# A change to a kernel

A Trainium2 kernel in Tile. Each change is traced through the code before it is run; then its result is given, and at the end why.

## The inputs

From the reference program:

~~~python
D_MODEL = 1024
BATCH = 1
SEQ = 256
DEPTH = 2
D_FF = 2752
HEAD_DIM = 64
HEAD_SLOTS = 16
NUM_BUCKETS = 32
T5_MAX_EXACT = 16
T5_MAX_DIST = 128
Q_BLOCK = 128
GATHER_Q_BLOCK = 32
RMS_EPS = 1e-6
NEG_INF = -1e30
MLA_HEADS = 8
MLA_NOPE = 64
MLA_ROPE = 32
MLA_V = 64
MLA_Q_LORA = 256
MLA_KV_LORA = 128
ROPE_THETA = 10000.0
NSA_HEADS = 8
NSA_GROUPS = 2
NSA_HPG = NSA_HEADS // NSA_GROUPS
NSA_CMP_LEN = 32
NSA_CMP_STRIDE = 16
NSA_CMP_HID = 256
NSA_SLC_BLOCK = 64
NSA_SLC_TOP = 8
NSA_WINDOW = 512
NSA_FORCED = 1e6
DIL_PAIRS = ((128, 1), (512, 4), (2048, 16))
DIL_HPG = 4
DIL_SLOTS = len(DIL_PAIRS) * DIL_HPG
MOBA_HEADS = 4
MOBA_BLOCK = 256
MOBA_TOP = 3
EV_SPLITS = (MLA_Q_LORA, MLA_KV_LORA, MLA_ROPE, NSA_HEADS * HEAD_DIM) + (NSA_GROUPS * HEAD_DIM,) * 6 + (3 * NSA_HEADS,)
EV_COLS = sum(EV_SPLITS)
EV_OUT = MLA_HEADS * MLA_V + NSA_HEADS * HEAD_DIM
OD_SPLITS = (DIL_SLOTS * HEAD_DIM,) * 3 + (MOBA_HEADS * HEAD_DIM,) * 3
OD_COLS = sum(OD_SPLITS)
def setup_inputs(seed: int = 0) -> dict:
    key = jax.random.key(seed)
    keys = iter(jax.random.split(key, 32))
    def nrm(shape, scale):
        return jax.random.normal(next(keys), shape, jnp.float32) * scale
    return {
        'x': nrm((BATCH, SEQ, D_MODEL), 1.0),
        'c': nrm((BATCH, D_MODEL), 1.0),
        't5_bias': nrm((NUM_BUCKETS, HEAD_SLOTS), 0.5),
        'ada_w': nrm((DEPTH, D_MODEL, 9 * D_MODEL), D_MODEL ** -0.5),
        'ada_b': nrm((DEPTH, 9 * D_MODEL), 0.02),
        'norm_g': 1.0 + nrm((DEPTH, 3, D_MODEL), 0.05),
        'ffn_w_in': nrm((DEPTH, 2, D_MODEL, 2 * D_FF), D_MODEL ** -0.5),
        'ffn_w_out': nrm((DEPTH, 2, D_FF, D_MODEL), D_FF ** -0.5),
        'ev_w_in': nrm((N_EVEN, D_MODEL, EV_COLS), D_MODEL ** -0.5),
        'ev_w_out': nrm((N_EVEN, EV_OUT, D_MODEL), EV_OUT ** -0.5),
        'mla_q_norm_g': 1.0 + nrm((N_EVEN, MLA_Q_LORA), 0.05),
        'mla_kv_norm_g': 1.0 + nrm((N_EVEN, MLA_KV_LORA), 0.05),
        'mla_w_uq': nrm((N_EVEN, MLA_Q_LORA, MLA_HEADS * (MLA_NOPE + MLA_ROPE)), MLA_Q_LORA ** -0.5),
        'mla_w_ukv': nrm((N_EVEN, MLA_KV_LORA, MLA_HEADS * (MLA_NOPE + MLA_V)), MLA_KV_LORA ** -0.5),
        'mla_qk_g': 1.0 + nrm((N_EVEN, 2, MLA_NOPE + MLA_ROPE), 0.05),
        'nsa_cmp_pe': nrm((N_EVEN, 2, NSA_CMP_LEN, HEAD_DIM), 0.1),
        'nsa_cmp_w1': nrm((N_EVEN, 2, NSA_CMP_LEN * HEAD_DIM, NSA_CMP_HID), (NSA_CMP_LEN * HEAD_DIM) ** -0.5),
        'nsa_cmp_w2': nrm((N_EVEN, 2, NSA_CMP_HID, HEAD_DIM), NSA_CMP_HID ** -0.5),
        'nsa_qk_g': 1.0 + nrm((N_EVEN, 2, HEAD_DIM), 0.05),
        'od_w_in': nrm((N_ODD, D_MODEL, OD_COLS), D_MODEL ** -0.5),
        'od_w_out': nrm((N_ODD, OD_OUT, D_MODEL), OD_OUT ** -0.5),
        'dil_qk_g': 1.0 + nrm((N_ODD, 2, HEAD_DIM), 0.05),
        'moba_qk_g': 1.0 + nrm((N_ODD, 2, HEAD_DIM), 0.05),
    }
def setup_inputs(seed=0):
    import zlib
    import numpy as np
    out = dict(_drawn_inputs(seed))
    spreads = {}
    factors = {'mla_q_norm_g': 8.0,
     'mla_kv_norm_g': 4.141,
     'mla_qk_g': 8.0,
     'nsa_cmp_pe': 4.83,
     'nsa_qk_g': 8.0,
     'dil_qk_g': 8.0,
     'moba_qk_g': 8.0}
    for name, (base, spread) in spreads.items():
        noise = np.random.default_rng([zlib.crc32(name.encode()), seed]).standard_normal(out[name].shape)
        drawn = base * np.exp(spread * noise) if base else spread * noise
        out[name] = jnp.asarray(drawn.astype(out[name].dtype))
    for name, factor in factors.items():
        out[name] = (out[name] * factor).astype(out[name].dtype)
    return out
~~~

## The kernel

This version passes the check below. Parts that the changes do not touch are left out, as marked.

~~~python
import math
from contextlib import ExitStack
import numpy as np
import concourse.bass as bass
import concourse.tile as tile
from concourse import mybir
from concourse._compat import with_exitstack
F32 = mybir.dt.float32
I32 = mybir.dt.int32
F32R = mybir.dt.float32r
AF = mybir.ActivationFunctionType
OP = mybir.AluOpType
AX = mybir.AxisListType
S = 256
# ... lines 15 to 36 left out
):
    nc = tc.nc
    V, A, G, T = nc.vector, nc.scalar, nc.gpsimd, nc.tensor
# ... lines 40 to 42 left out
    slots = ctx.enter_context(tc.tile_pool(name="slots", bufs=NS))
    hl = ctx.enter_context(tc.tile_pool(name="hl", bufs=HLN))
    keep = ctx.enter_context(tc.tile_pool(name="keep", bufs=1))
    small = ctx.enter_context(tc.tile_pool(name="small", bufs=4))
    psum = ctx.enter_context(tc.tile_pool(name="psum", bufs=4, space=bass.MemoryType.PSUM))
    dram = ctx.enter_context(tc.tile_pool(name="dram", bufs=1, space=bass.MemoryType.DRAM))
    ctx.enter_context(tc.manual_schedule())
    def acc():
        return psum.tile([128, 512], F32, tag="acc", name="acc")
    def wps():
        return psum.tile([128, 512], F32, tag="w", name="wps")
    jobs, tiles, done_flags = [], {}, []
# ... lines 55 to 61 left out
    live = []
    def pump():
        while nxt[0] < len(jobs):
# ... lines 65 to 74 left out
            t = slots.tile([128, SLOT], F32, name="slot")
# ... lines 76 to 102 left out
    def settle():
        while owed:
# ... lines 105 to 121 left out
        h = pool.tile([128, width], F32R, tag="H", name="H")
# ... lines 123 to 136 left out
    def piece(i):
        settle()
        while len(ready) <= i:
# ... lines 140 to 142 left out
    def pop(n=1, ahead=True):
# ... lines 144 to 146 left out
        while ahead and prep():
# ... lines 148 to 191 left out
                  lambda v: v.rearrange("p (k s c) -> p k s c", k=2, s=2), 128, 4 * n,
                  (h == 1 or u == 10) and kk + 2 == nk)
    def o_piece(f, u, ft):
        rows = 64 if (u, ft) == (10, 1) else 128
        add_piece(("o", f, u), lambda t: t[0:rows, 1024 * ft:1024 * ft + 1024], ident_dst, rows, 1024, ft == 1)
    def ffn_stream(f, ada, first=None):
        ada = list(ada)
        n = len(ada)
        share = [0, 1, 3, 5, 7, 8, 8] if first else [n * c // 5 for c in range(6)] + [n]
        phase[0] = f
        for c in range(6):
            for kh in range(4 if c < 5 else 2):
                if c == 0 and kh == 2 and first:
                    first()
                ab_job(f, c, kh)
            if c:
                o_job(f, 2 * c - 1)
            o_job(f, 2 * c)
            if f == 0 and c == 2:
                add_job("bias", lambda: write_bias())
            for a in ada[share[c]:share[c + 1]]:
                ada_job(*a)
        for u in range(11):
            if u == 0 and first:
                for uu in range(2):
                    for kp in range(2):
                        u_piece(f, uu, kp)
                for uu in range(2):
                    for kp in range(2, 4):
                        u_piece(f, uu, kp)
            elif not (u == 1 and first):
                for kp in range(4):
                    u_piece(f, u, kp)
            if 0 < u < 9:
                for ft in range(2):
                    o_piece(f, u - 1, ft)
        for u in range(8, 11):
            for ft in range(2):
                o_piece(f, u, ft)
    def norm_ada(n):
        i, b = divmod(n, 3)
        return [(i, 6 * b + s) for s in (0, 2, 1, 3)]
    def gate_ada(n):
        i, b = divmod(n, 3)
        return [(i, 6 * b + s) for s in (4, 5)]
# ... lines 237 to 247 stand in the diff
        m = (800, 920)[h]
        phase[0] = ("ev", -1)[h]
        for kh in range(4):
            add_job(("evi", h, kh), [(
                lambda t, m=m, d=d, n=n: t[:, 0:2 * m].rearrange("p (k c) -> p k c", k=2)[:, :, d:d + n],
                AP(ev_w_in, kh * 256 * 1720 + c, [[1720, 128], [128 * 1720, 2], [1, n]])) for d, c, n in EVC[h]])
            for k in range(2):
                add_piece(("evi", h, kh), lambda t, k=k, m=m: t[:, m * k:m * k + m], ident_dst, 128, m, k == 1)
            if (h, kh) in EVA:
                ada_job(*ev_ada.pop(0))
    add_job(("uq",), [
        (lambda t: t[:, 0:1536].rearrange("p (k c) -> p k c", k=2),
         AP(mla_w_uq, 0, [[768, 128], [128 * 768, 2], [1, 768]]))])
    add_job(("ukv",), [(lambda t: t[:, 0:1024], AP(mla_w_ukv, 0, [[1024, 128], [1, 1024]]))])
    for kv in range(2):
        for z in range(2):
            add_job(("w1", kv, z), [(
                lambda t: t[:, 0:2048].rearrange("p (k c) -> p k c", k=8),
                AP(nsa_cmp_w1, kv * 2048 * 256 + z * 1024 * 256, [[256, 128], [128 * 256, 8], [1, 256]]))])
    for a in ev_ada:
        ada_job(*a)
    for j in range(4):
        add_job(("evo", j), [(
            lambda t: t[:, 0:2048].rearrange("p (k c) -> p k c", k=2),
            AP(ev_w_out, 256 * j * D, [[D, 128], [128 * D, 2], [1, D]]))] if j < 2 else [(
                lambda t, g=g: t[64 * g:64 * g + 64, 0:2048].rearrange("p (k c) -> p k c", k=2),
                AP(ev_w_out, (512 + 256 * g + 128 * (j - 2)) * D, [[D, 64], [64 * D, 2], [1, D]])) for g in range(2)])
        for k in range(2):
            add_piece(("evo", j), lambda t, k=k: t[:, 1024 * k:1024 * k + 1024], ident_dst, 128, 1024, k == 1)
    ffn_stream(1, plan_ada["f1"])
    ffn_stream(2, plan_ada["f2"])
    od_ada = list(plan_ada["od"])
    for q in range(6):
        phase[0] = "od" if q < 2 else -1
        for kh in range(2):
            add_job(("odi", q, kh), [(
                lambda t: t[:, 0:2048].rearrange("p (k c) -> p k c", k=4),
                AP(od_w_in, kh * 512 * 3072 + (0, 1, 2, 4, 5, 3)[q] * 512, [[3072, 128], [128 * 3072, 4], [1, 512]]))])
            if q in (1, 3) and kh == 0:
                ada_job(*od_ada.pop(0))
            for k in range(2):
                add_piece(("odi", q, kh), lambda t, k=k: t[:, 1024 * k:1024 * k + 1024], ident_dst, 128, 1024, k == 1)
    for a in od_ada:
        ada_job(*a)
    for j in range(2):
# ... lines 293 to 297 left out
    ffn_stream(3, plan_ada["f3"])
# ... lines 299 to 369 left out
    def half_mean(v, m):
        V.tensor_scalar(v, v, 0.5 / m, 0.5 * EPS, op0=OP.mult, op1=OP.add)
    modS, modG, gates = {}, {}, {}
    def ada_steps(i, s, factor, eng):
        b, q = divmod(s, 6)
        n = 3 * i + b
        st = []
        first = n == 0 and q in (0, 2)
        def begin():
            st.append(small.tile([128, 512], F32, tag="ada", name="ada", bufs=3))
            if q >= 4:
                G.memset(st[0], 0.0)
                G.dma_start(st[0][0:1, :], AP(ada_b, i * 9 * D + s * 512, [[512, 1], [1, 512]]))
        def part(jh, js):
            if not st:
                begin()
            w = take(("ada", i, s, jh))[:, 0:2048].rearrange("p (j c) -> p j c", j=4)
            c4 = cact[:, 4 * jh:4 * jh + 4]
            a = st[0]
            if eng is V:
                for j in js:
                    if first and j == 3:
                        if jh == 0:
                            st.append(acc())
                        for c in range(4):
                            T.matmul(st[1][:, c:c + 1], lhsT=w[:, 3, 128 * c:128 * c + 128], rhs=c4[:, 3:4],
                                     start=jh == 0 and c == 0, stop=False, skip_group_check=True)
                    elif jh == 0 and j == 0 and q < 4:
                        V.tensor_scalar(a, w[:, j], c4[:, j:j + 1], None, op0=OP.mult)
                    else:
                        V.scalar_tensor_tensor(a, w[:, j], c4[:, j:j + 1], a, op0=OP.mult, op1=OP.add)
            else:
                G.tensor_tensor(w, w, c4[:, :, None].to_broadcast([128, 4, 512]), op=OP.mult)
                G.tensor_tensor(w[:, 0:2], w[:, 0:2], w[:, 2:4], op=OP.add)
                if jh == 0 and q < 4:
                    G.tensor_tensor(a, w[:, 0], w[:, 1], op=OP.add)
                else:
                    G.tensor_tensor(w[:, 0], w[:, 0], w[:, 1], op=OP.add)
                    G.tensor_tensor(a, a, w[:, 0], op=OP.add)
            if js[-1] == 3:
                done(("ada", i, s, jh))
        def finA():
            if q >= 4:
                st.extend(keep.tile([128, 512], F32R, tag="ytmp", name="ahl", bufs=2) for _ in range(2))
                A.activation(st[1], st[0], AF.Copy)
                owed.append(lambda: V.tensor_tensor(st[2], st[0], st[1].bitcast(F32), op=OP.subtract))
        def finB():
            settle()
            ps = st[1] if first else (acc if n == 0 and q < 4 else wps)()
            if q >= 4:
                if q == 4:
                    gates[n] = keep.tile([128, D], F32, tag="gate", name="gate", bufs=1)
                for z in range(2):
                    T.matmul(ps, lhsT=onesr, rhs=st[1 + z], start=z == 0, stop=z == 1)
                A.activation(gates[n][:, (q - 4) * 512:(q - 3) * 512], ps, AF.Copy, scale=factor)
                return
            for c in range(4):
                T.matmul(ps[:, c:c + 1], lhsT=st[0][:, 128 * c:128 * c + 128], rhs=ones,
                         start=c == 0 and not first, stop=c == 3, skip_group_check=True)
            bcol = vec[i][:, 4 * s:4 * s + 4]
            c0 = 4 * (q % 2)
            if q < 2:
                if n not in modS:
                    modS[n] = const.tile([128, 8], F32, name=f"modS{n}")
                V.tensor_tensor(modS[n][:, c0:c0 + 4], ps[:, 0:4], bcol, op=OP.add)
            else:
                if n not in modG:
                    modG[n] = const.tile([128, 8], F32, name=f"modG{n}")
                o = modG[n][:, c0:c0 + 4]
                V.scalar_tensor_tensor(o, ps[:, 0:4], 1.0, bcol, op0=OP.add, op1=OP.add)
                V.tensor_tensor(o, o, vec[2][:, 8 * n + c0:8 * n + c0 + 4], op=OP.mult)
        cut = ((0, 1), (2, 3)) if eng is V else ((0, 1, 2, 3),)
        return begin, [(("ada", i, s, jh), lambda jh=jh, js=js: part(jh, js)) for jh in range(2) for js in cut], finA, finB
    bgq, fins, tick = [], [], [0]
    TRE, TRF, TRO = 3, 4, 4
    SPL = (1, 0, 0)
    LB = nc.sync, nc.sync, nc.sync
    OF = (7, 8, 9, 10)
    TTJ = 5
    PRE = 1
    OG, FG, RG = 3, 4, 1
    C0, NT = 1, 3
# ... lines 452 to 457 stand in the diff
    def bg_fill(lst, eng=V):
        steps = [(3 * i + s // 6, ada_steps(i, s, 1.0 if (3 * i + s // 6) % 3 == 1 else 0.5, eng)) for i, s in lst]
        for z, (_, (_, parts, fa, fb)) in enumerate(steps):
            nb_ = steps[z + 1][1][0] if z + 1 < len(steps) and lst[z + 1][1] % 6 >= 4 else None
            def last(p=parts[-1][1], fa=fa, fb=fb, nb_=nb_, fbt=FBG if lst[z][1] % 6 >= 4 else FB):
                p()
                if nb_:
                    nb_()
                fins.append((tick[0] + 2, fa))
                fins.append((tick[0] + fbt, fb))
            for nm, p in parts[:-1]:
                bgq.append((index[nm], p))
            bgq.append((index[parts[-1][0]], last))
        if steps and lst[0][1] % 6 >= 4:
            steps[0][1][0]()
    def due(force=False):
        while fins and (force or fins[0][0] <= tick[0]):
            fins.pop(0)[1]()
    def bg(n=2):
        tick[0] += 1
        due()
        lim = index[pieces[npre[0]][0]] if npre[0] < len(pieces) else len(jobs)
        while bgq and n > 0 and bgq[0][0] < min(lim, nxt[0]):
            n -= 1
            bgq.pop(0)[1]()
    def bg_next():
        if len(fins) > 1:
            due(True)
        bgq.pop(0)[1]()
    def bg_flush():
        while bgq:
            bg_next()
        due(True)
    def xtile():
        return keep.tile([128, 1152], F32, tag="xn", name="xn", bufs=3)
    def norm_scale(t, v):
        r = small.tile([128, 1], F32, tag="nr", name="nr")
        rsqrt(r, v, 1)
        xn = xtile()[:, 0:D]
        V.tensor_scalar(xn, xs[t], r, None, op0=OP.mult)
        return xn
    def norm_turn(two, bank):
        pss = []
        for t, q, xn in two:
            pss.append(bank())
            for k in range(4):
                T.transpose(pss[-1][:, 128 * k:128 * k + 128], xn[:, (4 * q + k) * 128:(4 * q + k + 1) * 128], ident)
        return pss
    def norm_T(n, two, y, pss):
        yH, yL = y
        yts = []
        for z, ((t, q, _), ps) in enumerate(zip(two, pss)):
            yt = keep.tile([128, 4, 128], F32, tag="ytmp", name="ytmp", bufs=2)
            for k in range(4):
                kk = 4 * q + k
                src = ps[:, 128 * k:128 * k + 128]
                g, sh = modG[n][:, kk:kk + 1], modS[n][:, kk:kk + 1]
                if z == 0:
                    V.tensor_scalar(yt[:, k], src, g, sh, op0=OP.mult, op1=OP.add)
                else:
                    A.activation(yt[:, k], src, AF.Identity, bias=sh, scale=g)
            yts.append(yt)
        for yt, (t, q, _) in zip(yts, two):
            qs, tsl = slice(4 * q, 4 * q + 4), slice(128 * t, 128 * t + 128)
            A.activation(yH[:, t, qs], yt, AF.Copy)
# ... lines 523 to 547 left out
    class Block:
# ... lines 549 to 561 left out
        def tr(self, t, bank=wps):
# ... lines 563 to 567 left out
            norm_T(self.n + 1, two, self.y, norm_turn(two, bank))
# ... lines 569 to 585 left out
    def ffn(f, blk, ada, begin=None):
        n = (0, 2, 3, 5)[f]
        if not begin:
            bg_fill(ada)
        with (es0 if f == 0 else ExitStack()) as es:
# ... lines 591 to 594 left out
            if not begin:
                more()
            fp = fp0 if f == 0 else es.enter_context(tc.tile_pool(name=f"ffn{f}", bufs=2))
            st = {}
            o = None
            def mmU(ab, t, kp, m, h, l):
                yH, yL = blk.y
                for kk in range(2):
                    k = 2 * kp + kk
                    tsl = slice(128 * t, 128 * t + 128)
                    sl = slice(kk * 2 * m, (kk + 1) * 2 * m)
                    mm3(ab[:, 0:2 * m], yH[:, t, k], yL[:, t, k], h[:, sl], l[:, sl], k == 0, k == 7)
            def silu(u, ab, m, ts=(0, 1)):
                for t in ts:
                    s = fp.tile([128, 256], F32, tag="s", name="s", bufs=2)
                    A.activation(s[:, 0:m], ab[t][:, 0:m], AF.Silu)
                    gt = fp.tile([128, 256], F32, tag="g", name="g", bufs=4)
                    V.tensor_tensor(gt[:, 0:m], s[:, 0:m], ab[t][:, m:2 * m], op=OP.mult)
                    st[u, t] = gt
            def TT(u, ts, bank=wps):
                m = 256 if u < 10 else 192
                if ts[0] == 0:
                    st[u, "T"] = fp.tile([128, 2, 2, S], F32R, tag="gT", name="gT", bufs=3)
                gT = st[u, "T"]
                ps = bank()
                for ft in range(2):
                    mm = min(128, m - 128 * ft)
                    for t in ts:
                        T.transpose(ps[0:mm, 256 * ft + 128 * t:256 * ft + 128 * t + 128],
                                    st[u, t][:, 128 * ft:128 * ft + mm], ident)
                tsl = slice(128 * ts[0], 128 * ts[-1] + 128)
                if m == 256:
                    split_evac((gT[:, 0, :, tsl], gT[:, 1, :, tsl]),
                               ps.rearrange("p (f c) -> p f c", f=2)[:, :, tsl])
                else:
                    for ft, mm in ((0, 128), (1, 64)):
                        split_evac((gT[0:mm, 0, ft, tsl], gT[0:mm, 1, ft, tsl]),
                                   ps[0:mm, 256 * ft + 128 * ts[0]:256 * ft + 128 * ts[-1] + 128])
            def O(u, t, ft, h, l, qs=(0, 1)):
                mm = 64 if (u, ft) == (10, 1) else 128
                gT = st[u, "T"]
                tsl = slice(128 * t, 128 * t + 128)
                for q in qs:
                    sl = slice(512 * q, 512 * q + 512)
                    mm3(o[t][q], gT[0:mm, 0, ft, tsl], gT[0:mm, 1, ft, tsl], h[0:mm, sl], l[0:mm, sl],
                        u == 0 and ft == 0, u == 10 and ft == 1)
            def step():
                pop()
                bg(1)
            if begin:
                abs_ = begin(mmU)
                bg_fill(ada)
                for u in range(2):
                    silu(u, abs_[u], 256)
                late_setup()
            else:
                abs_ = [[wps(), wps()] for _ in range(2)]
                blk.res(1, AHF)
                for j in range(HLN + XN):
                    mmU(abs_[j // 4][0], 0, j % 4, 256, *piece(j))
                    if j == TRF:
                        piece(HLN + XN - 1)
                        blk.tr(1, acc)
                silu(0, abs_[0], 256, (0,))
                for j in range(HLN + XN):
                    mmU(abs_[j // 4][1], 1, j % 4, 256, *piece(0))
                    pop()
                    if j == 3:
                        silu(0, abs_[0], 256, (1,))
                    if j == TTJ:
                        TT(0, (0, 1), acc)
                for j in range(HLN + XN, 8):
                    for t in range(2):
                        mmU(abs_[1][t], t, j % 4, 256, *piece(0))
                    step()
                silu(1, abs_[1], 256)
            o = [[acc(), acc()] for _ in range(2)]
            if begin:
                TT(0, (0, 1))
            for ft in range(2):
                for t in range(2):
                    O(0, t, ft, *piece(0))
                step()
            for u in range(2, 11):
                m = 256 if u < 10 else 192
                ab = [wps(), wps()]
                for kp in range(4):
                    for t in range(2):
                        mmU(ab[t], t, kp, m, *piece(0))
                    if kp == 0:
                        TT(u - 1, (0, 1))
                    step()
                silu(u, ab, m)
                if u == 10:
                    bg_flush()
                    break
                if begin and u == 8:
                    setup_cm.__exit__(None, None, None)
                    more()
# ... lines 694 to 726 left out
    def attention(ap, units, stile, lag, fill=lambda i: None):
        n = len(units)
        nbmax = max(len(u["br"]) for u in units)
        st = {}
        def s0(i):
            u = units[i]
            st[i] = []
            for qT, kT, _, _ in u["br"]:
                ps = wps()
                T.matmul(ps[:, 0:128], lhsT=qT[:, 0:128], rhs=kT[:, 0:128], start=True, stop=True)
                T.matmul(ps[:, 128:384], lhsT=qT[:, 128:256], rhs=kT[:, 0:256], start=True, stop=True)
                st[i].append(ps)
        def logits(i):
# ... lines 740 to 742 left out
            for b, (_, _, M, _) in enumerate(u["br"]):
                ps = st[i][b]
# ... lines 745 to 752 left out
            st[i] = (s, nm)
        def exps(i):
            s, nm = st[i]
# ... lines 756 to 760 left out
            st[i] = (s, den)
        def scale(i):
            u = units[i]
            nb = len(u["br"])
            p, den = st[i]
# ... lines 766 to 778 left out
        def turns(i):
            p, _ = st[i]
            pss = []
            for b in range(len(units[i]["br"])):
                ps = acc()
# ... lines 784 to 786 left out
            st[i] = pss
        def out_of(i):
            pt = ap.tile([128, nbmax, 384], F32, tag="PT", name="PT", bufs=2)
            for b, ps in enumerate(st[i]):
# ... lines 791 to 794 left out
            st[i] = pt
        def s3(i):
            pair = [(units[j], st.pop(j), j % 2) for j in (i - 1, i)]
            o = acc()
            first = True
            if "extra" in units[i]:
                units[i]["extra"](o)
                first = False
            for b in range(nbmax):
                for z in range(2):
                    for u, pt, hp in pair:
# ... lines 806 to 809 left out
                        T.matmul(o[64 * hp:64 * hp + 64, 128 * z:256], lhsT=v[z], rhs=pt[:, b, 256 * z:256 + 128 * z],
                                 start=first and b == 0 and z == 0, stop=b == nb - 1 and z == 1,
                                 skip_group_check=True)
            st["o"] = (units[i]["dst"], o)
        def s4():
            if "o" in st:
                d, o = st.pop("o")
# ... lines 817 to 842 left out
    def out_proj(oT, nj, n):
        o = [[acc(), acc()] for _ in range(2)]
# ... lines 845 to 852 left out
            for t in range(2):
                mm(t, j, *piece(0))
            pop()
        for t in range(2):
            for j in range(HLN - 1):
                split[0] = G if t and j < OG else V
                mm(t, nj - HLN + j, *piece(0 if t else j))
                if t:
                    pop()
            for q in range(2):
                mm(t, nj - 1, *piece(0 if t else HLN - 1), qr=(q,))
            split[0] = V
            if t:
                blk.tr(0)
                pop()
            else:
                blk.res(0)
        return blk
    def load_bias(dst, b0, eng):
        for a in range(0, 128, NCOPY):
            eng.dma_start(dst[a:a + NCOPY], AP(scr, b0 * NCOPY * 384 + 127 - a,
                                             [[383, NCOPY], [NCOPY * 384, dst.shape[1]], [1, 256]]))
    def even(blk, ada):
        bg_fill(ada)
        pa = [[acc(), acc()] for _ in range(2)]
        pb = []
        def mm(a, h, t, k, ph, pl):
            yH, yL = blk.y
            tsl = slice(128 * t, 128 * t + 128)
            for z, (d, _, n) in enumerate(EVC[h]):
                mm3(a[t][z][:, 0:n], yH[:, t, k], yL[:, t, k], ph[:, d:d + n], pl[:, d:d + n], k == 0, k == 7)
        def proj1(k0, k1):
            for k in range(k0, k1):
                for t in range(2):
                    mm(pb, 1, t, k, *piece(0))
                pop()
                bg(PB[k])
        with tc.tile_pool(name="hlev", bufs=4) as ph:
            open_extra(ph, 4, ("ev",), 800)
            blk.res(1, AHE)
            for k in range(8):
                mm(pa, 0, 0, k, *piece(k))
                if k == TRE:
                    piece(7)
                    blk.tr(1)
# ... lines 898 to 903 stand in the diff
            vml = [ep.tile([128, 8, 64], F32, name=f"vml{t}") for t in range(2)]
            qT = ep.tile([128, 4, S], F32, name="qTn")
            kT = ep.tile([128, 2, S], F32, name="kTn")
            gt = ep.tile([128, 2, 24], F32, name="gt")
            VB = ep.tile([128, 4, 2, 64], F32, name="VB")
            PcT = ep.tile([128, S], F32, name="PcT")
            hT = ep.tile([128, 128], F32, name="hT")
            cc = ep.tile([30, 2, 64], F32, name="cc")
            kcT = ep.tile([128, 2, 16], F32, name="kcT")
            Pc = ep.tile([128, 16, 16], F32, name="Pc")
            w2 = ep.tile([128, 2, 2, 64], F32, name="w2")
            G.dma_start(w2, AP(nsa_cmp_w2, 0, [[64, 128], [256 * 64, 2], [128 * 64, 2], [1, 64]]))
            G.memset(kcT, 0.0)
            G.memset(Pc, 0.0)
            e1_cm = tc.tile_pool(name="ev1", bufs=1)
            e1 = e1_cm.__enter__()
            rtab = e1.tile([128, 2, 2, 2, 32], F32, name="rtab")
            for t in range(2):
                for q in range(2):
                    G.tensor_tensor(rtab[:, t, q, 0, :], rope[:, t, 0:32], ropeg[:, q, :], op=OP.mult)
                    G.tensor_tensor(rtab[:, t, q, 1, 0:16], rope[:, t, 32:48], ropeg[:, q, 16:32], op=OP.mult)
                    G.tensor_tensor(rtab[:, t, q, 1, 16:32], rope[:, t, 48:64], ropeg[:, q, 0:16], op=OP.mult)
            def rot(dst, src, nh, tab):
                t1 = e1.tile([128, 8, 32], F32, name="rot1", tag="rot1")
                t2 = e1.tile([128, 8, 32], F32, name="rot2", tag="rot2")
                G.tensor_tensor(t1[:, 0:nh], src, tab[:, None, 0, :].to_broadcast([128, nh, 32]), op=OP.mult)
                G.tensor_tensor(t2[:, 0:nh, 0:16], src[:, :, 16:32],
                                tab[:, None, 1, 0:16].to_broadcast([128, nh, 16]), op=OP.mult)
                G.tensor_tensor(t2[:, 0:nh, 16:32], src[:, :, 0:16],
                                tab[:, None, 1, 16:32].to_broadcast([128, nh, 16]), op=OP.mult)
                G.tensor_tensor(dst, t1[:, 0:nh], t2[:, 0:nh], op=OP.add)
            pb.extend([wps(), wps()] for _ in range(2))
            proj1(0, 2)
            c32 = ((0, 256, 256), (256, 384, 128), (384, 416, 32))
            cqn = [e1.tile([128, 416], F32, name=f"cqn{t}") for t in range(2)]
            kn = [ep.tile([128, 2, 128], F32, name=f"kn{t}") for t in range(2)]
            qn = ep.tile([128, 2, 4, 2, 64], F32, name="qn")
            jk = xtile()
            ss = small.tile([128, 2, 3], F32, tag="mss", name="mss")
            rr = small.tile([128, 2, 3], F32, tag="mrr", name="mrr")
            for t in range(2):
                for q, (c0, c1, m) in enumerate(c32):
                    A.activation(jk[:, 0:c1 - c0], pa[t][0][:, c0:c1], AF.Square, accum_out=ss[:, t, q:q + 1])
            kcd = xtile()[:, 0:1024].rearrange("p (t a b c) -> p t a b c", t=2, a=4, b=2)
            for t in range(2):
                A.activation(kcd[:, t], pa[t][1][:, 0:256].rearrange("p (a c) -> p a c", a=4)[:, :, None, :]
                             .to_broadcast([128, 4, 2, 64]), AF.Copy)
            for q, (_, _, m) in enumerate(c32):
                half_mean(ss[:, :, q], m)
            rsqrt(rr.rearrange("p a b -> p (a b)"), ss.rearrange("p a b -> p (a b)"), 6)
            for t in range(2):
                V.tensor_copy(kn[t][:, 0], pa[t][1][:, 256:384])
                for q, (c0, c1, _) in enumerate(c32):
                    V.tensor_scalar(cqn[t][:, c0:c1], pa[t][0][:, c0:c1], rr[:, t, q:q + 1], None, op0=OP.mult)
            krt = e1.tile([128, 2, 32], F32, name="krt")
            for t in range(2):
                rot(krt[:, t:t + 1], cqn[t][:, None, 384:416], 1, rtab[:, t, 1])
            proj1(2, 4)
            cT = e1.tile([128, 3, S], F32, name="cT")
            for q in range(3):
                ps = acc()
                for t in range(2):
                    T.transpose(ps[:, 128 * t:128 * t + 128], cqn[t][:, 128 * q:128 * q + 128], ident)
                scaled_evac(cT[:, q, :], ps[:, 0:256], vcol(32 + q))
            T4 = keep.tile([128, 4, S], F32, tag="gate", name="T4", bufs=1)
            for t in range(2):
                ps = acc()
                for a in range(4):
                    T.transpose(ps[:, 128 * a:128 * a + 128], kcd[:, t, a].rearrange("p a c -> p (a c)"), ident)
                pv = ps.rearrange("p (a c) -> p a c", a=4)
                V.tensor_copy(T4[0:64, :, 128 * t:128 * t + 128], pv[0:64])
                if t == 0:
                    V.tensor_copy(T4[64:128, :, 0:127], pv[64:128, :, 1:128])
                else:
                    V.tensor_copy(T4[64:128, :, 127:255], pv[64:128])
            AA = xtile()[:, 0:1024].rearrange("p (v i a) -> p v i a", v=2, i=16)
            G.memset(AA[:, :, :, 30:32], 0.0)
            for kv in range(2):
                pe = vec[3][:, 16 * kv:16 * kv + 16]
                for g in range(2):
                    src = T4[:, 2 * kv + g, :].rearrange("p (n r) -> p r n", r=16)
                    for z in range(2):
                        G.tensor_tensor(AA[:, kv, 8 * z:8 * z + 8, 15 * g:15 * g + 15],
                                        src[:, 0:16:2, z:z + 15],
                                        pe[:, 8 * z:8 * z + 8, None].to_broadcast([128, 8, 15]), op=OP.add)
            proj1(4, 6)
            wuq = take(("uq",))[:, 0:1536].rearrange("p (k c) -> p k c", k=2)
            qps = [[acc(), acc()] for _ in range(2)]
            for t in range(2):
                for z, (c0, c1) in enumerate(((0, 480), (480, 768))):
                    for k in range(2):
                        T.matmul(qps[t][z][:, 0:c1 - c0], lhsT=cT[:, k, 128 * t:128 * t + 128],
                                 rhs=wuq[:, k, c0:c1], start=k == 0, stop=k == 1)
            done(("uq",))
            hsp = ((0, 5), (5, 8))
            ssq = small.tile([128, 2, 16], F32, tag="ssq", name="ssq")
            rq = small.tile([128, 2, 16], F32, tag="rq", name="rq")
            for t in range(2):
                jk = xtile()
                for z, (h0, h1) in enumerate(hsp):
                    A.activation(jk[:, h0 * 96:h1 * 96], qps[t][z][:, 0:(h1 - h0) * 96], AF.Square)
                jq = jk[:, 0:768].rearrange("p (h c) -> p h c", c=96)
                V.tensor_reduce(ssq[:, t, 0:8], jq[:, :, 0:64], axis=AX.X, op=OP.add)
                V.tensor_reduce(ssq[:, t, 8:16], jq[:, :, 64:96], axis=AX.X, op=OP.add)
            half_mean(ssq[:, :, 0:8], 64)
# ... lines 1009 to 1025 left out
            kps = [[acc(), acc()] for _ in range(2)]
# ... lines 1027 to 1051 left out
            ph = acc()
# ... lines 1053 to 1065 left out
            def turn(src, dst, sc, t):
                for hh in range(2):
                    ps = acc()
# ... lines 1069 to 1094 left out
            with tc.tile_pool(name="ev2", bufs=1) as e2:
# ... lines 1096 to 1106 left out
                def nsaT(t):
                    tsl = slice(128 * t, 128 * t + 128)
                    ps = acc()
# ... lines 1110 to 1112 left out
                    ps = acc()
# ... lines 1114 to 1116 left out
                def fold():
                    hold["p"] = acc()
# ... lines 1119 to 1128 left out
                def c1():
                    hv = hT.rearrange("p (v k c) -> p v k c", v=2, k=2)
                    pc = hold["p"] = acc()
# ... lines 1132 to 1137 left out
                def c2():
                    ps = hold["p"] = acc()
                    T.matmul(ps[:, 0:64], lhsT=cp[0:30, CP_SEL:CP_SEL + 128], rhs=cc[:, 1], start=True, stop=True)
                    half_mean(sk, 64)
                    rsqrt(rk, sk, 1)
                    V.tensor_scalar(kcn, cc[:, 0:1, :].to_broadcast([30, 2, 64]), rk, None, op0=OP.mult)
                    A.activation(vrep, ps[:, 0:64], AF.Copy)
                def c3():
                    ps = hold["p"] = acc()
                    T.transpose(ps[:, 0:30], kcn.rearrange("p a c -> p (a c)"), ident[0:30, 0:30])
                    for g in range(2):
                        gs = slice(64 * g, 64 * g + 64)
                        V.tensor_scalar(kcT[gs, g, 0:15], ps[gs, 15 * g:15 * g + 15], gk["n"][gs], None, op0=OP.mult)
                def c4():
                    V.tensor_tensor(VB.rearrange("p a g c -> p (a g) c"), vrep[:, None, :].to_broadcast([128, 8, 64]),
                                    cp[:, CP_HM:CP_HM + 8, None].to_broadcast([128, 8, 64]), op=OP.mult)
                    ps = hold["p"] = acc()
                    psv = ps[:, 0:256].rearrange("q (t h n) -> q t h n", t=2, h=8)
                    for t in range(2):
                        for p in range(4):
                            T.matmul(psv[:, t, 2 * p:2 * p + 2, :], lhsT=qT[:, p, 128 * t:128 * t + 128], rhs=kcT,
                                     start=True, stop=True)
                def c5():
                    psv = hold["p"][:, 0:256].rearrange("q (a n) -> q a n", n=16)
                    V.tensor_tensor(Sc, psv[:, :, 0:15], bias_c.rearrange("q t h n -> q (t h) n"), op=OP.add)
                    V.tensor_reduce(cm, Sc, axis=AX.X, op=OP.max)
                    V.tensor_tensor(Sc, Sc, cm[:, :, None].to_broadcast([128, 16, 15]), op=OP.subtract)
                    A.activation(Sc, Sc, AF.Exp)
                def c6():
                    S4 = Sc.rearrange("q (t h) n -> q t h n", t=2)
                    V.tensor_tensor(S4, S4, mc01[:, :, None, :].to_broadcast([128, 2, 8, 15]), op=OP.mult)
                    V.tensor_reduce(cd, Sc, axis=AX.X, op=OP.add)
                    V.tensor_scalar(cd, cd, 1e-30, None, op0=OP.max)
                    V.reciprocal(cd, cd)
                    c4d = cd.rearrange("q (t p g) -> q t p g", t=2, g=2)
                    V.tensor_tensor(c4d, c4d, gt.rearrange("q t (g p b) -> q t p g b", g=2, p=4)[:, :, :, :, 0], op=OP.mult)
                    V.tensor_tensor(Pc[:, :, 0:15], Sc, cd[:, :, None].to_broadcast([128, 16, 15]), op=OP.mult)
                def c7():
                    ps = hold["p"] = acc()
                    for t in range(2):
                        T.transpose(ps[:, 128 * t:128 * t + 128],
                                    Pc[:, 8 * t:8 * t + 8, :].rearrange("q h n -> q (h n)"), ident)
                def c8():
                    V.tensor_copy(PcT, hold["p"][:, 0:256])
                chain = [c0, c1, c2, c3, c4, c5, c6, c7, c8]
                def fill(i):
                    if i == C0 - 1:
                        fold()
                    if i in (NT, NT + 1):
                        nsaT(i - NT)
                    if C0 <= i < C0 + 9:
                        chain[i - C0]()
                    bg(PA[i])
                    if i >= 13:
                        prep(True)
                gv = gt.rearrange("q t (h b) -> q h b t", b=3)
                o2 = []
                def dst2(p):
                    if not o2:
                        o2.append(ybuf(1, F32R).rearrange("p (j z c) -> p j z c", j=4, z=2))
                    return o2[0][:, p, 0, :], o2[0][:, p, 1, :]
                def mk2(p, g):
                    h = 4 * g + p
                    def extra_(o_):
                        T.matmul(o_[:, 0:256], lhsT=VB[:, p].rearrange("p g c -> p (g c)"), rhs=PcT, start=True,
                                 stop=False, skip_group_check=True)
                    gs = slice(64 * g, 64 * g + 64)
                    return dict(br=[(qT[gs, p, :], kT[gs, b, :], ba[:, h, :],
                                     [vn[t][:, b, 64 * g:64 * g + 64] for t in range(2)]) for b in range(2)],
                                extra=extra_, gate=gv[:, h, 1:3, :], dst=lambda: dst2(p))
                units = [dict(br=[(qTm[:, h, :], kTm[:, h, :], cmask, [vml[t][:, h, :] for t in range(2)])],
                              dst=(oT[:, h // 2, 0, :], oT[:, h // 2, 1, :])) for h in range(8)]
                sx = [xtile().rearrange("p (b c) -> p b c", b=3) for _ in range(3)]
                free = [(x, b) for x in range(3) for b in range(3)]
                def ring(nb_):
                    got = [free.pop(0) for _ in range(nb_)]
                    free.extend(got)
                    return [sx[x][:, b] for x, b in got]
                attention(e2, units + [mk2(p, g) for p in range(4) for g in range(2)], ring, 2, fill)
                bg_flush()
                return out_proj(lambda j: (oT[:, j, 0], oT[:, j, 1]) if j < 4 else
                                (o2[0][:, j - 4, 0], o2[0][:, j - 4, 1]), 8, 1)
    def odd(blk, ada):
        bg_fill(ada)
        def mm(a, t, kp, h, l):
            yH, yL = blk.y
            tsl = slice(128 * t, 128 * t + 128)
            for kk in range(2):
                k = 2 * kp + kk
                mm3(a[t], yH[:, t, k], yL[:, t, k], h[:, 512 * kk:512 * kk + 512],
                    l[:, 512 * kk:512 * kk + 512], k == 0, k == 7)
        a01 = [[acc(), acc()] for _ in range(2)]
        with tc.tile_pool(name="hlod", bufs=4) as ph:
            open_extra(ph, 4, ("od",))
            blk.res(1, AHO)
            for j in range(8):
                mm(a01[j // 4], 0, j % 4, *piece(j))
                if j == TRO:
                    piece(7)
                    blk.tr(1)
# ... lines 1238 to 1241 left out
        with tc.tile_pool(name="od", bufs=1) as op_:
# ... lines 1243 to 1283 left out
            def proj(c):
                a = [(wps if c == 2 else acc)() for _ in range(2)]
                for kp in range(4):
# ... lines 1287 to 1289 left out
                    if c < 2 + POB:
                        bg(1)
# ... lines 1292 to 1294 left out
            def trans(c):
                for qn, m, h0, kind in nat.pop(c, []):
                    for t in range(2):
                        ps = wps()
# ... lines 1299 to 1311 left out
            with tc.tile_pool(name="od2", bufs=1) as o2:
# ... lines 1313 to 1328 left out
                def fill(i):
                    bg(PO[i])
# ... lines 1331 to 1333 left out
    def transpose_rows(r):
        n = rows[r].shape[0]
        ps = acc()
        T.transpose(ps[:, 0:n], rows[r], ident[0:n, 0:n])
        A.activation(vec[r], ps[:, 0:n], AF.Copy)
    def late_setup():
# ... lines 1340 to 1344 left out
        for k in range(4):
            ps = acc()
# ... lines 1347 to 1352 left out
        ps = acc()
# ... lines 1354 to 1361 left out
    def startup(mmU):
        ab = [[wps(), wps()] for _ in range(2)]
        bg_fill(norm_ada(0))
# ... lines 1365 to 1382 left out
        pss = norm_turn(two[0], acc)
# ... lines 1384 to 1387 left out
        for q in range(2):
            due(True)
            norm_T(0, two[q], blk0.y, pss)
            if q == 0:
                piece(3)
                pss = norm_turn(two[1], acc)
# ... lines 1394 to 1405 left out
    blk = ffn(0, blk0, plan_ada["f0"], begin=startup)
    blk = even(blk, plan_ada["ev"])
    with ExitStack() as es12:
        blk = ffn(1, blk, plan_ada["f1"])
        blk = ffn(2, blk, plan_ada["f2"])
    blk = odd(blk, plan_ada["od"])
    ffn(3, blk, plan_ada["f3"])
# ... lines 1413 to 1451 left out
def kernel(**inputs):
# ... lines 1453 to 1460 left out
    for name, a in every:
        a = _np.ascontiguousarray(a)
        arrays[f"in_{name}_dram"] = a
        args.append(nc.dram_tensor(f"in_{name}_dram", a.shape, _mybir.dt.from_np(a.dtype), kind="ExternalInput").ap())
    for i, (shape, dtype) in enumerate(_OUTS):
        dt = _mybir.dt.from_np(_np.dtype(dtype))
        args.append(nc.dram_tensor(f"out_{i}_dram", shape, dt, kind="ExternalOutput").ap())
# ... lines 1468 to 1471 left out
~~~

## The check

Each version is built for the chip and then run in the instruction-level simulator with its race detector on. The run must end, and the outputs must be finite and agree with the reference within bounds. A version can fail by a data race, a semaphore race, a deadlock, NaN or inf, wrong values, a read of memory that it has not written, or a refusal by the build. The simulator fills memory that was never written with NaN and refuses most reads of bytes that still belong to an earlier tile. Tile gives a tile its slot at its first write; tiles of one tag take their slots in the order in which the code first writes them, while other ready work may be reordered; a deadlock over slots is found when the kernel is built. The race detector takes semaphore waits and drains, with what follows from them, as order. Queue order serves between TensorE's matmuls and transposes, except in the row-tile case below; on another engine it does not order a compute instruction's write after an earlier compute instruction's read, whatever the distance. It also counts as data races, when nothing orders them, two engines on one PSUM bank and 32-partition quadrant, reads included; two matmuls from different row tiles of one tiling mode into one bank and quadrant; and two Pool instructions in which different Q7 cores both read or both write the same 16 partitions, the cores being counted from each operand's start partition. A wait on an engine's compute instruction covers its earlier compute instructions. Most reads of SBUF or PSUM bytes last written under another tensor's name are refused, padding included.

## Change 1, to the kernel above

~~~diff
--- before.py
+++ after.py
@@ -237,11 +237,11 @@
     add_job("x", lambda: [nc.sync.dma_start(xs[t], AP(x_in, t * 128 * D, [[D, 128], [1, D]])) for t in range(2)])
     for a in norm_ada(0)[0:2]:
         ada_job(*a)
-    plan_ada = {"f0": gate_ada(0) + norm_ada(1) + norm_ada(2)[0:2], "ev": gate_ada(1) + norm_ada(2)[2:4],
+    plan_ada = {"f0": gate_ada(0) + norm_ada(1) + norm_ada(2)[0:2], "ev": norm_ada(2)[2:4] + gate_ada(1),
                 "f1": gate_ada(2) + norm_ada(3) + norm_ada(4)[0:2], "f2": norm_ada(4)[2:4] + gate_ada(3) + norm_ada(5),
                 "od": gate_ada(4), "f3": gate_ada(5)}
     ffn_stream(0, plan_ada["f0"], first=lambda: [ada_job(*a) for a in norm_ada(0)[2:4]])
-    EVA = ((0, 2), (1, 0), (1, 2))
+    EVA = ((0, 0), (0, 1), (0, 2), (0, 3), (1, 1), (1, 3))
     EVC = (((0, 0, 416), (416, 928, 384)), ((0, 416, 512), (512, 1312, 408)))
     ev_ada = [(*a, (jh,)) for a in plan_ada["ev"] for jh in range(2)]
     for h in range(2):
@@ -452,6 +452,7 @@
     AHE, AHF, AHO = 1, 1, 1
     FB, FBG = 5, 5
     PA = 1, 1, 1, 1, 1, 1, 1, 1, 1, 1, 1, 1, 1, 1, 1, 1, 1, 1, 1, 0
+    PC = 1, 1, 1, 1, 1, 1, 1, 1
     PB = 1, 1, 1, 1, 1, 1, 1, 1
     PO = 1, 1, 1, 1, 1, 1, 1, 1, 1, 1, 1, 0
     POB = 2
@@ -898,6 +899,7 @@
             for k in range(8):
                 mm(pa, 0, 1, k, *piece(0))
                 pop()
+                bg(PC[k])
             close_extra()
         with tc.tile_pool(name="ev", bufs=1) as ep:
             vn = [ep.tile([128, 2, 128], F32, name=f"vn{t}") for t in range(2)]
~~~

### Trace

1. The hunks in order.
- `plan_ada["ev"]` becomes `norm_ada(2)[2:4] + gate_ada(1)`, that is (0,13), (0,15), (0,10), (0,11). It touches the tags "ada" (bufs=3), "gate" (bufs=1), "ytmp" (bufs=2), PSUM tag "w", and `modS[2]`, `modG[2]`, `gates[1]`.
- `EVA` grows from three to six entries, so six ada half-jobs enter the "evi" job stream, in pool `slots`.
- `PC` is eight ones.
- `bg(PC[k])` is added to the second `pa` loop of `even`: eight more ticks before `proj1`.

2. Job order. `ev_ada` has 8 entries. The stream is evi00, 13/0, evi01, 13/1, evi02, 15/0, evi03, 15/1, evi10, evi11, 10/0, evi12, evi13, 10/1, uq, ukv, four w1, 11/0, 11/1. Six pops from eight entries leave two for `for a in ev_ada`. No index runs out.

3. `bgq` holds 16 parts, four per step, since `cut = ((0, 1), (2, 3))`. `lst[0][1] % 6` is 1, so no `begin` runs in `bg_fill`; `part` covers this with `if not st: begin()`. For q=1 and q=3 the first write of `a` is the `tensor_scalar` at `jh == 0 and j == 0 and q < 4`. For step 10, `nb_` in the last part of step 15 runs `G.memset(st[0], 0.0)`. No accumulator is read unwritten.

4. Ticks, counted from the entry of `even`. `bg` runs a part when `bgq[0][0] < min(lim, nxt[0])`. `pump`, `prep` and `pop` are partly left out. `piece(7)` has already readied all eight h=0 pieces, so `lim` is at or past evi10, above all four jobs of steps 13 and 15. With those jobs issued, ticks 1 to 4 run step 13 and ticks 5 to 8 run step 15. `fins` receives fa13@6, fb13@9, fa15@10, fb15@13.

5. Is a "w" slot free for fb13 and fb15? `pb.extend([wps(), wps()] for _ in range(2))` makes four "w" tiles in a pool with `bufs=4`. `proj1(0, 2)` at k=0 writes all four (two t, two z of `EVC[1]`) before its `bg(PB[0])`, which is tick 9. There `due()` pops fb13, and `ps = ... (acc if n == 0 and q < 4 else wps)()` with n=2 gives a fifth "w" tile. Its four matmuls are traced between k=0 and k=1 of `pb`.

6. That tile needs a `pb` tile released. A `pb` tile is released only after its matmuls for k=1 to 7 and its readers. Those matmuls are traced after fb13's. The Trainium skill, page "PSUM — Partial Sum Buffer", states that matmuls start and complete in program order on TensorE. The kernel enters `tc.manual_schedule()`, whose code is not printed. If the traced order is the engine order, fb13's matmul waits for a slot that later matmuls hold: a cycle. If ready work may be reordered, the remaining `pb` matmuls write existing tiles and could pass it. Then fb13's delay matters only for `modS[2]`, needed after `out_proj`.

7. Does the passing version avoid this window? There 10/0 follows evi02, 10/1 follows evi10, 11/0 follows evi12. Ticks in `proj1` are 1 to 8. Step 10 runs at ticks 1 to 4 at the earliest, giving fa10@6 and fb10@9. Tick 9 is the first `fill` in `attention`, after `proj1` ends. So `FBG = 5` placed the first "w" allocation just past the life of `pb`. The change moves two such allocations, ticks 9 and 13, inside it. Should `nxt[0]` delay step 13 by up to seven ticks, fb13 still lands on ticks 10 to 16, all inside `proj1`.

8. The "gate" tag. Step 10 parts need 10/0 below `lim`, which passes evi11 once its pieces are ready; 10/1 sits behind evi13. The earliest parts are ticks 9 and 10, then the rest at 12 and 13, with fb10@18, the second attention tick. `T4` is made after `proj1(2, 4)`, tick 12, and is last read by the `AA` adds before `proj1(4, 6)`. `gates[1]` is first written after that, so bufs=1 suffices.

9. The "ada" tag. Tiles 13, 15, 10 fill three slots. Tile 11 begins in the last part of step 10, tick 13 or later, and needs tile 13 released by fb13's matmuls reading `st[0]`. Its `G.memset` on GpSimd would then stall with fb13.

10. "ytmp": fa13 and fa15 do nothing, as `q >= 4` is false. fa10@15 takes both slots until fb10, and no `norm_T` call is printed in that span. The added VectorE parts use SBUF operands from partition 0 with ops already legal there. `pa` lives in "acc", which fb13 does not touch.

11. Weighing. No new unwritten read, illegal operand or space growth appears. The fifth "w" tile at tick 9, traced amid the open `pb` groups, has no free slot under the traced TensorE order, which the manual schedule most likely keeps. The version is expected to deadlock over PSUM slots, found at build.

Verdict before the run: it deadlocks (chance of passing: 12 in 100).

### Result

The version deadlocked.

~~~text
DeadlockException: Deadlock detected!
Tile wps_2255 (needed by I-2256, InstMatmult from kernel.py::427) is waiting for a slot of tag 'w' of pool 'psum' (bufs=4); all of that tag's slots are held by wps_2235, wps_2236, wps_2237, wps_2238.
Tile H_2275 (needed by I-2277, InstActivation from kernel.py::125) is waiting for a slot of tag 'H' (without tag= or offset=, a tile's tag is its name) of pool 'hl' (bufs=4); all of that tag's slots are held by H_2111, H_2128, H_2140, H_2251.
Tile slot_2281 (needed by I-2282, InstDMACopy from kernel.py::77) is waiting for a slot of tag 'slot' (without tag= or offset=, a tile's tag is its name) of pool 'slots' (bufs=8); all of that tag's slots are held by slot_2120, slot_2146, slot_2149, slot_2169, slot_2171, slot_2189, slot_2191, slot_2193.
If the tiles on a line above must be live at the same time, raise bufs= for their tag or give some of them another tag.
  line 1470, in kernel: with _tile.TileContext(nc) as tc:
~~~

## Trying a fix

Steps 5 and 6 hold: `wps_2255`, needed by I-2256 at line 427, is fb13's tile; `wps_2235` to `wps_2238` are `pb`. The added `bg(PC[k])` sets it off; `H_2275` and `slot_2281` likely queue behind it. Both norm finishes must precede `pb.extend`; "acc" is full of `pa`.

~~~diff
--- before.py
+++ after.py
@@ -901,4 +901,5 @@
                 pop()
                 bg(PC[k])
+            due(True)
             close_extra()
         with tc.tile_pool(name="ev", bufs=1) as ep:
~~~

Ticks 1 to 8 finish steps 13 and 15, so the forced `due` takes and releases their two "w" tiles before `pb` is written. Step 10 likely ends at tick 12 or 13, which puts fb10 at 17 or 18, in `attention`. The risks are a half-job issued late, which would leave fb15 inside `proj1`, and a slot or "ytmp" conflict in left-out lines. The first message, with fb13 exactly at tick 9, makes a pass likely. Chance of passing: 82 in 100.

The patched version passed the check.

The run confirms that finishing the norm steps ahead of `proj1` removes the fifth "w" tile; the patched version was not run on a chip. It cures the fault and gives up what is left of the `FB` delay for both. "Both norm finishes must precede `pb.extend`" is too strict: the `pa` readers are traced before `proj1(2, 4)`, so "acc" could serve fb15 at tick 13. At tick 9 "acc" is still full of `pa`, so it could not serve fb13 there. Issue times rested on left-out lines; a norm step whose last part ran at ticks 9 to 11 would have its `finB` at ticks 14 to 16 and would still meet the full tag in `proj1`.

## Why change 1 failed

The rule comes from the build: a tag with `bufs=4` cannot give a fifth tile a slot while the four holders are released only by instructions ordered behind that tile's first write. Under `tc.manual_schedule()` the build did not move them ahead. In the passing kernel, step (0,10) finished at tick 4 at the earliest, so its `finB` came at tick 9 or later, after the eight `proj1` ticks.

On a chip. The build stops while the instructions are being ordered, so no program exists and nothing reaches a chip.

The trace in hindsight. Step 5 found the full tag. The result settles step 6's open doubt: the build did not reorder the later `pb` matmuls past the waiting one. Step 4's ticks rested on the left-out `pump`, `prep` and `pop`; the message gives no tick, and the pass of the patched version agrees with them. Step 9's "ada" stall does not appear among the message's waiting tags, so it stays unconfirmed. Step 6's "needed after `out_proj`" is loose: `blk.tr(0)` calls `norm_T(self.n + 1, ...)` inside `out_proj`, which `even` calls with n=1, so `modS[2]` appears to be read already at its end; this does not touch the verdict.

To carry over. When a change adds or moves ticks of a deferred background queue, recount on which tick each deferred tile is first written. Check that its tag has a free slot there, or one that earlier instructions release. Here all four slots were held by tiles whose remaining matmuls and readers are traced later.
